# A change to a kernel

A Trainium2 kernel in Tile. Each change is traced through the code before it is run; then its result is given, and at the end why.

## The inputs

From the reference program:

~~~python
D_MODEL = 1024
BATCH = 1
SEQ = 1024
DEPTH = 1
DEC_BATCH = 8
DEC_SEQ = 8
PAST_LEN = 2048
PAGE_SIZE = 128
SB_HEADS = 8
SB_HEAD_DIM = 64
SB_WIDTH = SB_HEADS * SB_HEAD_DIM
Q_BLOCK = 128
SB_BIAS_HI = -6.0
SB_BIAS_LO = -11.0
RET_HEADS = 4
RET_QK_DIM = 128
RET_V_DIM = 256
RET_QK_WIDTH = RET_HEADS * RET_QK_DIM
RET_V_WIDTH = RET_HEADS * RET_V_DIM
RET_CHUNK = 128
ROPE_BASE = 10000.0
D_FF = 2816
NORM_EPS = 1e-6
POOL_NUM = 5
POOL_DEN = 4
IN_WIDTH = 3 * SB_WIDTH + 2 * RET_QK_WIDTH + 2 * RET_V_WIDTH + 2 * D_MODEL
kernel_name = 'stickbreak_retention_hybrid_step'
F32 = jnp.float32
_drawn_inputs = setup_inputs
def setup_inputs(seed: int = 0) -> dict:
    key = jax.random.key(seed)
    ks = jax.random.split(key, 32)
    n_pages = PAST_LEN // PAGE_SIZE
    n_used = DEC_BATCH * n_pages
    n_pool = (n_used * POOL_NUM) // POOL_DEN
    def w(k, shape, fan_in):
        return jax.random.normal(k, shape, F32) * (fan_in ** -0.5)
    def gain(k, dim):
        return 1.0 + 0.02 * jax.random.normal(k, (DEPTH, dim), F32)
    page_table = jax.random.permutation(ks[5], n_pool)[:n_used].reshape(DEC_BATCH, n_pages).astype(jnp.int32)
    sb_bias = (jnp.linspace(SB_BIAS_HI, SB_BIAS_LO, SB_HEADS, dtype=F32)[None, :]
               + 0.1 * jax.random.normal(ks[21], (DEPTH, SB_HEADS), F32))
    return {
        'x_prompt': jax.random.normal(ks[0], (BATCH, SEQ, D_MODEL), F32),
        'x_sample': jax.random.normal(ks[1], (DEC_BATCH, DEC_SEQ, D_MODEL), F32),
        'cache_k': jax.random.normal(ks[2], (DEPTH, n_pool, PAGE_SIZE, SB_HEADS, SB_HEAD_DIM), F32),
        'cache_v': jax.random.normal(ks[3], (DEPTH, n_pool, PAGE_SIZE, SB_HEADS, SB_HEAD_DIM), F32),
        'state_ret': jax.random.normal(ks[4], (DEPTH, DEC_BATCH, RET_HEADS, RET_QK_DIM, RET_V_DIM), F32),
        'page_table': page_table,
        'g_ffn1_pre': gain(ks[6], D_MODEL),
        'w_ffn1_gu': w(ks[7], (DEPTH, D_MODEL, 2 * D_FF), D_MODEL),
        'w_ffn1_down': w(ks[8], (DEPTH, D_FF, D_MODEL), D_FF),
        'g_ffn1_post': gain(ks[9], D_MODEL),
        'g_mix_pre': gain(ks[10], D_MODEL),
        'w_in': w(ks[11], (DEPTH, D_MODEL, IN_WIDTH), D_MODEL),
        'sb_bias': sb_bias,
        'ret_gn_g': gain(ks[12], RET_V_WIDTH),
        'w_sb_out': w(ks[13], (DEPTH, SB_WIDTH, D_MODEL), SB_WIDTH),
        'w_ret_out': w(ks[14], (DEPTH, RET_V_WIDTH, D_MODEL), RET_V_WIDTH),
        'w_o': w(ks[15], (DEPTH, D_MODEL, D_MODEL), D_MODEL),
        'g_mix_post': gain(ks[16], D_MODEL),
        'g_ffn2_pre': gain(ks[17], D_MODEL),
        'w_ffn2_gu': w(ks[18], (DEPTH, D_MODEL, 2 * D_FF), D_MODEL),
        'w_ffn2_down': w(ks[19], (DEPTH, D_FF, D_MODEL), D_FF),
        'g_ffn2_post': gain(ks[20], D_MODEL),
    }
def setup_inputs(seed=0):
    import zlib
    import numpy as np
    out = dict(_drawn_inputs(seed))
    spreads = {}
    factors = {'g_ffn1_post': 3.889,
     'ret_gn_g': 11.274,
     'g_mix_post': 11.009,
     'g_ffn2_pre': 19.286,
     'g_ffn2_post': 36.031,
     'cache_k': 4.668,
     'cache_v': 3.713,
     'sb_bias': 4.122,
     'w_sb_out': 3.578}
    for name, (base, spread) in spreads.items():
        noise = np.random.default_rng([zlib.crc32(name.encode()), seed]).standard_normal(out[name].shape)
        drawn = base * np.exp(spread * noise) if base else spread * noise
        out[name] = __import__('jax').numpy.asarray(drawn.astype(out[name].dtype))
    for name, factor in factors.items():
        out[name] = (out[name] * factor).astype(out[name].dtype)
    return out
~~~

## The kernel

This version passes the check below. Parts that the changes do not touch are left out, as marked.

~~~python
import math
from contextlib import ExitStack
from functools import partial
from itertools import chain
import concourse.bass as bass
import concourse.tile as tile
from concourse import mybir
from concourse._compat import with_exitstack
from concourse.masks import make_identity
F32 = mybir.dt.float32
F32R = mybir.dt.float32r
I32 = mybir.dt.int32
AF = mybir.ActivationFunctionType
ALU = mybir.AluOpType
PSUM = bass.MemoryType.PSUM
DRAM = bass.MemoryType.DRAM
P = 128
# ... lines 18 to 21 left out
TP = 1024
TD = 64
T = TP + TD
CH = [(0, 384), (384, 384), (768, 320)]
TOK = [(128 * i, min(128, T - 128 * i)) for i in range(9)]
NB = 8
# ... lines 28 to 30 left out
RH = 4
RC = 256
EPS = 1e-6
# ... lines 34 to 50 left out
class Trunk:
    def __init__(self, ctx, tc, io):
        self.ctx, self.tc, self.nc, self.io = ctx, tc, tc.nc, io
# ... lines 54 to 64 left out
    def t(self, pool, shape, tag, dtype=F32, bufs=None):
        kw = {} if bufs is None else {"bufs": bufs}
        return pool.tile(shape, dtype, tag=tag, name=self.nm(tag), **kw)
    def bank(self, tag):
        bufs = {"pa": 2, "pb": 2, "pc": 3, "pm": 1}[tag]
        return self.t(self.psum, [P, 512], tag, bufs=bufs)
    def hi(self, dst, src):
        return self.nc.scalar.activation(dst, src, AF.Copy)
    def lo(self, dst, src, hi, eng=None):
        (eng or self.nc.vector).tensor_tensor(dst, src, hi.bitcast(F32), op=ALU.subtract)
# ... lines 75 to 80 left out
        before = {}
# ... lines 82 to 93 left out
    def mm3(self, ps, wh, wl, xh, xl, first, last, more=False):
# ... lines 95 to 101 left out
    def unit(self, src, pool=None, sfx="", eng=None, raw=None):
# ... lines 103 to 125 left out
        nc, io = self.nc, self.io
# ... lines 127 to 131 left out
        self.ident = self.t(cp, [P, P], "ident")
        make_identity(nc, self.ident)
        self.ones = self.t(cp, [P, P], "ones")
# ... lines 135 to 169 left out
        io = self.io
# ... lines 171 to 182 left out
    def parts(self, u, b, src, k=slice(None), eng=None):
# ... lines 184 to 189 left out
        for b, src in zip((B11, B12, B21, B22), (q11, q12, q21, q22)):
# ... lines 191 to 256 left out
    def x_scale(self, pl, ss, at):
# ... lines 258 to 260 left out
        sv = ss.rearrange("p (j q) -> p j q", q=2)
# ... lines 262 to 283 left out
        at = [(0, P), (P, P)]
# ... lines 285 to 302 left out
        tiles = list(self.token_tiles(o0, T - o0))
# ... lines 304 to 335 left out
    def squares(self, pl, src, n, kn, ks=None, width=320):
        nc = self.nc
        for d in range(kn):
            if d == 0:
                a = self.t(pl, [P, width], "acc")
            sq = self.t(pl, [P, width], "sq", bufs=2 if width < 512 else 4) if d else a
            nc.scalar.activation(sq[:, :n], src[:, d, :n], AF.Square)
            if d:
                nc.vector.tensor_tensor(a[:, :n], a[:, :n], sq[:, :n], op=ALU.add)
        return a
# ... lines 346 to 348 left out
    def square_rows(self, pl, src, n, kn, out, width):
        nc = self.nc
        w, at = self.rows_at(n)
        for d in range(kn):
            sq = self.t(pl, [P, width], "sq", bufs=2)
# ... lines 354 to 376 left out
        w, at = self.rows_at(n)
# ... lines 378 to 384 left out
        w, at = self.rows_at(n)
        for j, o in enumerate(at):
            self.nc.tensor.matmul(out[:, o : o + w], self.ones[:w, :], dg[:w, j, :w], start=True, stop=True)
    def rstd(self, pl, a, n, kn, tag):
        out = self.bank(tag)
        with self.tc.high_priority():
            w, at = self.rows_at(n)
            self.row_sums(a, out, w, at, n)
            self.spread(self.diagonals(pl, n, kn, out), n, out)
        return out
# ... lines 395 to 472 left out
    def swiglu_hidden(self, w, u, n):
# ... lines 474 to 484 left out
        def parts(c, h):
# ... lines 486 to 509 left out
        nc.scalar.activation(p1, px[:, :n], AF.Copy)
        py = self.bank("pb")
        product(py, "S2", T2)
        tt(u2, py[:, :n], p1, op=ALU.add)
        pw = self.bank("pa")
        product(pw, "S3", T3)
        tt(p7, pw[:, :n], u2, op=ALU.add)
        pz = self.bank("pb")
        product(pz, "S1", T1)
        tt(p7, pz[:, :n], p7, op=ALU.add)
# ... lines 520 to 525 left out
        tt(c21, pw[:, :n], u2, op=ALU.add)
        tt(h1, h1, c21, op=ALU.mult)
        parts(slice(0, n), h1)
        product(pz, "S4", B22, False, True, True)
        tt(h2, pz[:, :n], u2, op=ALU.add)
        nc.scalar.activation(h2, h2, AF.Silu)
        tt(h2, h2, p7, op=ALU.mult)
        parts(slice(n, 2 * n), h2)
        yield hh, hl
    def right(self):
        yc = ExitStack()
        with self.tc.using_default_side("right"):
            y = [self.t(self.pool(f"y{p}", yc), [P, KD, 2 * n], f"y{p}") for p, (o, n) in enumerate(PASSES)]
# ... lines 539 to 550 left out
    def ffn(self, q, y, wgu, wdown, chunks, side, begin):
        nc = self.nc
        with self.fctx as ctx:
# ... lines 554 to 558 left out
            def down(p, g, dw, hid):
                o0 = PASSES[p][0]
                for o, n in chunks[p] if p or g + 2 < NF else ((0, 256), (256, 256)):
                    c = slice(o - o0, o - o0 + n)
                    for d in range(KD):
                        dd = slice(d * P, (d + 1) * P)
                        ps = self.bank("pc")
                        for j, ((wh, wl), (hh, hl)) in enumerate(zip(dw, hid)):
# ... lines 567 to 570 left out
                        else:
                            nc.vector.tensor_tensor(y[p][:, d, c], y[p][:, d, c], ps[:, :n], op=ALU.add)
            for p, (o, n) in enumerate(PASSES):
                before = None
                for g in range(0, NF, 2):
# ... lines 576 to 584 left out
                    for i, gen in enumerate(gens):
# ... lines 586 to 601 left out
                    sums = self.late_sums(q)
                before()
    def gates_out(self, specs, pool=None):
        nc, io = self.nc, self.io
        ws = [self.unit(self.cols(io["w_in"][0], cb * P), pool=pool if i > 3 else None, sfx="g" if i > 3 else "",
                        eng=nc.gpsimd if pool else None)
              for i, (cb, _, _) in enumerate(specs)]
        for c, (o, n) in enumerate(CH):
            for (wh, wl), (cb, row, silu) in zip(ws, specs):
                ps = self.bank("pa")
# ... lines 612 to 618 stand in the diff
                nc.sync.dma_start(row[:, o : o + n], g[:, :n])
                yield
    def gate_steps(self, specs, after=None):
        nc, io = self.nc, self.io
        ws = [self.unit(self.cols(io["w_in"][0], cb * P)) for cb, _, _ in specs]
        yield
        for c, (o, n) in enumerate(CH):
            for (wh, wl), (_, row, _) in zip(ws, specs):
                ps = self.bank("pa")
                for k in range(KD):
# ... lines 629 to 635 stand in the diff
            if after is not None:
                after(c)
    def fill(self, k=1, after=None):
        if after is None and len(self.marks) >= BEHIND:
            after = self.marks[-BEHIND]
        while self.tiles and len(self.live) < 2:
            gen = self.tiles.pop(0)
            next(gen)
            self.live.append(gen)
# ... lines 645 to 656 left out
    def ret_prep(self, c):
# ... lines 658 to 668 left out
        def parts():
            for k in range(KD):
                self.hi(h[:, k, :n], lf[:, k, :n])
                self.lo(l[:, k, :n], lf[:, k, :n], h[:, k, :n])
                yield
        self.prep.append(parts())
# ... lines 675 to 677 left out
    def ret_steps(self, d):
        nc, io = self.nc, self.io
        wh, wl = self.unit(self.cols(io["w_ret_out"][0], d * P), eng=nc.gpsimd)
        yield
        for c, (o, n) in enumerate(CH):
            while len(self.prep) > 2 - c:
                self.prep_step()
            ps = self.bank("pa")
            for k in range(KD):
# ... lines 687 to 693 stand in the diff
                yield
    def through(self, gen, k, other=None):
        due = 0.0
        for _ in gen:
            due += k
            self.prep_step()
            while due >= 1.0:
                due -= 1.0
                if other is None or next(other, self) is self:
                    self.fill(1)
    def prompt_sb(self):
        nc, io = self.nc, self.io
        win = io["w_in"][0]
        with ExitStack() as ctx:
# ... lines 708 to 716 left out
            nc.vector.tensor_scalar(biasn, bias, -1.0, None, op0=ALU.mult)
            lanes = (slice(0, 64), slice(64, 128))
            heads = {}
            def proj(p):
                qs = [self.t(qp, [P, TP], "qs", F32R, bufs=3) for e in range(2)]
                kh = [self.t(qp, [P, TP], "kh", F32R, bufs=3) for e in range(2)]
                kl = [self.t(qp, [P, TP], "kl", F32R, bufs=3) for e in range(2)]
# ... lines 724 to 726 left out
                def ev_q(c, o, n, ps):
                    m = min(n, TP - o)
                    for e in range(2):
                        self.hi(qs[e][lanes[e], o : o + m], ps[lanes[e], :m])
                        self.lo(qs[e][lanes[1 - e], o : o + m], ps[lanes[e], :m], qs[e][lanes[e], o : o + m])
                    if m < n:
                        nc.scalar.activation(self.qdec[:, p, :], ps[:, m:n], AF.Copy)
                def natural(src, c, o, n):
                    pt = self.bank("pc")
                    for j in range(3):
                        w = min(P, n - j * P)
                        nc.tensor.transpose(pt[:w, j * P : (j + 1) * P], src[:, j * P : j * P + w], self.ident)
                    return pt
                def out_rows(pt, c, o, n, rows_out, new):
                    st = self.t(sp, [P, 384], "nat", bufs=1)
                    w = 3 if c < 2 else 2
                    nc.scalar.activation(st[:, : w * P], pt[:, : w * P], AF.Copy)
                    dst = rows_out[0, 0].rearrange("(a q) h d -> q a (h d)", q=P)
                    nc.sync.dma_start(dst[:, o // P : o // P + w, p * P : (p + 1) * P],
                                        st[:, : w * P].rearrange("q (a x) -> q a x", x=P))
                    if c == 2:
                        nc.scalar.activation(new[:64, p * P : (p + 1) * P], pt[:64, 256:384], AF.Copy)
                    return st
                def ev_k(c, o, n, ps):
                    m = min(n, TP - o)
                    kf = self.t(sp, [P, 384], "kf", bufs=1)
                    nc.scalar.activation(kf[:, :n], ps[:, :n], AF.Copy)
                    for e in range(2):
                        a, b = lanes[e], lanes[1 - e]
                        self.hi(kh[e][a, o : o + m], ps[a, :m])
                        self.lo(kl[e][a, o : o + m], ps[a, :m], kh[e][a, o : o + m])
                        nc.gpsimd.dma_start(kh[e][b, o : o + m], kh[e][a, o : o + m])
                        nc.gpsimd.dma_start(kl[e][b, o : o + m], kl[e][a, o : o + m])
                    out_rows(natural(kf, c, o, n), c, o, n, io["k_rows_prompt"], self.knew)
                def ev_v(c, o, n, ps):
                    vf = self.t(sp, [P, 384], "kf", bufs=1)
                    nc.scalar.activation(vf[:, :n], ps[:, :n], AF.Copy)
                    pt = natural(vf, c, o, n)
                    w = 3 if c < 2 else 2
                    out_rows(pt, c, o, n, io["v_rows_prompt"], self.vnew)
                    pv = pt[:, : w * P].rearrange("q (a e d) -> q a e d", e=2, d=64)
                    a0 = o // P
                    for e in range(2):
                        self.hi(vs[e][:, a0 : a0 + w, 0:64], pv[:, :, e, :])
                        self.lo(vs[e][:, a0 : a0 + w, 64:128], pv[:, :, e, :], vs[e][:, a0 : a0 + w, 0:64])
# ... lines 772 to 774 left out
                for x, ev in enumerate((ev_q, ev_k, ev_v)):
                    nxt = self.unit(cols[x + 1]) if x < 2 else None
                    for c, (o, n) in enumerate(CH):
# ... lines 778 to 789 left out
            def head(h):
                qs, kh, kl, vs = heads.pop(h)
                for c in range(4):
                    ats = [None] * (c // 2 + 1)
                    def weights(bt, g, w, half, ats=ats):
                        if ats[g] is None:
                            ats[g] = [self.t(ap_, [P, 4, 256], "at", F32R, bufs=5) for x in range(2)]
                        tp = self.bank("pc")
                        for j in range(w):
                            nc.tensor.transpose(tp[:, j * P : (j + 1) * P], bt[:, j * P : (j + 1) * P], self.ident)
                        tv = tp[:, : w * P].rearrange("q (j x) -> q j x", x=P)
                        ah = ats[g][0][:, :w, half * P : (half + 1) * P]
                        self.hi(ah, tv)
                        self.lo(ats[g][1][:, :w, half * P : (half + 1) * P], tv, ah)
                    def values(c=c, ats=ats):
                        po = self.bank("pm")
                        last = 2 * c + 1
                        for j in range(last + 1):
                            lo = 0 if j < last else P
# ... lines 809 to 818 left out
                    for half in range(2):
# ... lines 820 to 822 left out
                        for g in range(i // 4, -1, -1):
# ... lines 824 to 831 left out
                            pt = self.t(bp, [P, 516], "pt", bufs=2)
# ... lines 833 to 864 left out
    def decode_sb(self):
        nc, io = self.nc, self.io
# ... lines 867 to 870 left out
        with ExitStack() as ctx:
# ... lines 872 to 897 left out
            qd = self.t(kp_, [P, 2, 576], "qd", F32R)
# ... lines 899 to 902 left out
            def logits(g, ats):
# ... lines 904 to 910 left out
                def stick(z, w, left, masked=None):
                    pt = self.t(dp, [P, 516], "pt", bufs=2)
# ... lines 913 to 961 left out
                def product(bt, ps, b2, j, m, kth, ktl):
# ... lines 963 to 966 left out
                    if m == 3:
                        tmp = self.t(dp, [64, 512], "ztmp", bufs=1)
                        nc.scalar.activation(tmp, ps[64:128, :], AF.Copy)
                        nc.vector.tensor_tensor(
                            bt[b2 * 64 : b2 * 64 + 64, :].rearrange("q (h x i) -> q h i x", h=2, i=2),
                            ps[0:64, :].rearrange("q (h i x) -> q h i x", h=2, i=2),
                            tmp.rearrange("q (h i x) -> q h i x", h=2, i=2), op=ALU.add)
# ... lines 974 to 979 left out
                for j in range(NG - 1, -1, -1):
                    bt = self.t(dp, [P, 512], "bt", bufs=2)
                    for b2 in range(2):
# ... lines 983 to 985 left out
                        for m in range(4):
                            tp = self.bank("pc")
                            for i in range(4):
                                nc.tensor.transpose(tp[:, i * P : (i + 1) * P],
                                                    kp[i // 2][:, (i % 2) * 512 + m * P : (i % 2) * 512 + (m + 1) * P],
                                                    self.ident)
                            kth = self.t(kp_, [P, 512], "kth", F32R, bufs=3)
                            ktl = self.t(kp_, [P, 512], "ktl", F32R, bufs=3)
                            self.hi(kth, tp)
                            self.lo(ktl, tp, kth)
# ... lines 996 to 1010 left out
            def values(g, ats):
# ... lines 1012 to 1016 left out
                for b2 in range(2):
                    po = self.bank("pm")
                    late = []
                    for j in range(NG, -1, -1):
                        for i in range(4 if j < NG else 1):
# ... lines 1022 to 1028 left out
                            self.hi(vh, src)
                            self.lo(vl, src, vh)
# ... lines 1031 to 1037 left out
                    nc.scalar.activation(tmp, po[64:128, :], AF.Copy)
                    nc.vector.tensor_tensor(od[b2 * 64 : b2 * 64 + 64, :], po[0:64, :], tmp, op=ALU.add)
                tp = self.bank("pc")
                for m in range(4):
                    nc.tensor.transpose(tp[:, m * P : (m + 1) * P], od[:, m * P : (m + 1) * P], self.ident)
                for e in range(2):
                    ln = slice(64 * e, 64 * e + 64)
                    for m in range(4):
                        src = tp[ln, m * P : (m + 1) * P].rearrange("q (b x) -> q b x", x=64)
                        src = src[:, :, (2 * m + e) * 8 : (2 * m + e) * 8 + 8]
                        dst = ost[ln, m, g * 16 : g * 16 + 16].rearrange("q (b t) -> q b t", t=8)
                        nc.vector.tensor_copy(dst, src)
# ... lines 1050 to 1072 left out
            nc.sync.dma_start(self.osT.rearrange("(m q) t -> q m t", q=P)[:, :, TP:T], ost)
    def retention(self):
        nc, io = self.nc, self.io
        win = io["w_in"][0]
        gam = [1.0 - 2.0 ** (-5 - h) for h in range(RH)]
        with ExitStack() as ctx:
            rp = self.pool("ret", ctx)
            cos = self.t(rp, [P, T], "cos")
            sin = self.t(rp, [P, T], "sin")
            nc.sync.dma_start(cos, io["c_cos"])
# ... lines 1083 to 1110 stand in the diff
                                                       self.gain["ret_gn_g"][:, gk : gk + 1], rs[:, :n],
                                                       op0=ALU.mult, op1=ALU.mult)
                    nc.vector.tensor_tensor(oc[:, :, :n], oc[:, :, :n], gs[:, :, :n], op=ALU.mult)
                    nc.sync.dma_start(self.orT[r * 256 : (r + 1) * 256, o : o + n].rearrange(
                        "(v q) t -> q v t", q=P), oc[:, :, :n])
                def ev_rope(full):
                    def ev(c, o, n, ps):
                        xs = self.t(rp, [P, 384], "rxs", bufs=2)
                        dst = full[:, o : o + n]
                        nc.scalar.activation(xs[0:64, :n], ps[64:128, :n], AF.Copy)
                        nc.scalar.activation(xs[64:128, :n], ps[0:64, :n], AF.Copy)
                        nc.vector.tensor_tensor(dst, ps[:, :n], cos[:, o : o + n], op=ALU.mult)
                        nc.vector.tensor_tensor(xs[:, :n], xs[:, :n], sin[:, o : o + n], op=ALU.mult)
                        nc.vector.tensor_tensor(dst, dst, xs[:, :n], op=ALU.add)
                    return ev
                def ev_v(vt):
                    def ev(c, o, n, ps):
                        m = min(n, TP - o)
                        vf = self.t(rp, [P, 384], "rxs", bufs=2)
                        nc.scalar.activation(vf[:, :n], ps[:, :n], AF.Copy)
                        pt = self.bank("pc")
                        for j in range(3):
                            w = min(P, n - j * P)
                            nc.tensor.transpose(pt[:w, j * P : (j + 1) * P], vf[:, j * P : j * P + w], self.ident)
                        a, w = o // P, m // P
                        pv = pt[:, : w * P].rearrange("q (a x) -> q a x", x=P)
                        dh = vh[:, a : a + w, vt * P : (vt + 1) * P]
# ... lines 1138 to 1144 stand in the diff
                for vt in range(2):
                    self.dense(self.unit(self.cols(win, 2560 + r * 256 + vt * P)), self.u, "pa", ev_v(vt))
                self.all(self.gates_out([self.g_gates[2 * r]]))
# ... lines 1148 to 1166 stand in the diff
                nc.vector.tensor_tensor(sd, pz[:64, :64], ddec, op=ALU.mult)
                qm = self.t(rp, [P, 576], "qm")
                nc.gpsimd.memset(qm, 0.0)
# ... lines 1170 to 1181 stand in the diff
                    cs = slice(m * RC, (m + 1) * RC)
                    parts = []
                    for nm_, full in (("rqh", qf), ("rkh", kf)):
                        h = self.t(rp, [P, RC], nm_, F32R, bufs=2)
                        l = self.t(rp, [P, RC], nm_ + "l", F32R, bufs=2)
                        self.hi(h, full[:, cs])
                        self.lo(l, full[:, cs], h)
                        parts.append((h, l))
                    (qh, ql), (kh, kl) = parts
                    pt = self.bank("pc")
                    kdh = self.t(rp, [P, 2, P], "kdh", F32R, bufs=2)
                    kdl = self.t(rp, [P, 2, P], "kdl", F32R, bufs=2)
                    for s in range(2):
                        nc.tensor.transpose(pt[:, s * P : (s + 1) * P],
                                            kf[:, m * RC + s * P : m * RC + (s + 1) * P], self.ident)
                        dk = rk[:, r, s : s + 1]
                        nc.scalar.activation(kdh[:, s, :], pt[:, s * P : (s + 1) * P], AF.Copy, scale=dk)
                        nc.vector.scalar_tensor_tensor(kdl[:, s, :], pt[:, s * P : (s + 1) * P], dk,
                                                       kdh[:, s, :].bitcast(F32), op0=ALU.mult, op1=ALU.subtract)
                    pz = self.bank("pb")
# ... lines 1202 to 1215 stand in the diff
                        self.hi(qdh, qd)
                        self.lo(qdl, qd, qdh)
                    po = self.bank("pb")
                    for vt in range(2):
                        vc = slice(vt * P, (vt + 1) * P)
                        out = po[:, vt * RC : (vt + 1) * RC]
                        for s in range(2):
                            a = 2 * m + s
                            cc = slice(s * RC, (s + 1) * RC)
# ... lines 1225 to 1228 left out
                    finish(po.rearrange("q (v c) -> q v c", v=2), m * RC, RC)
                    pS = self.bank("pm")
                    for s in range(2):
                        a = 2 * m + s
                        self.mm3(pS[:, :256], kdh[:, s, :], kdl[:, s, :], vh[:, a, :], vl[:, a, :], s == 0, s == 1)
                    nst = self.t(rp, [P, 256], "rst", bufs=2)
                    if m == 0:
                        nc.vector.tensor_copy(nst, pS[:, :256])
                    else:
                        nc.vector.scalar_tensor_tensor(nst, st, gam[r] ** RC, pS[:, :256], op0=ALU.mult, op1=ALU.add)
                    st = nst
                    if m < last:
                        sh = self.t(rp, [P, 256], "rsh", F32R)
                        sl = self.t(rp, [P, 256], "rsl", F32R)
                        self.hi(sh, st)
# ... lines 1244 to 1250 stand in the diff
                for vt in range(2):
                    self.last = nc.tensor.transpose(pt[:, vt * 64 : (vt + 1) * 64], on[:, vt * P : (vt + 1) * P],
                                                    self.ident[:64, :64]).ins
                finish(pt[:, :128].rearrange("q (v c) -> q v c", v=2), TP, TD)
    def mixer_in(self, ends, done):
        nc, io = self.nc, self.io
        with ExitStack() as ctx:
            self.gstage = self.pool("gst", ctx)
            self.g_gates = [(28 + d, self.grT[d * P : (d + 1) * P, :], True) for d in range(KD)]
# ... lines 1260 to 1280 left out
            with ExitStack() as ctx2:
# ... lines 1282 to 1284 left out
                self.qdec = self.t(kp, [P, 4, TD], "qdec")
# ... lines 1286 to 1291 left out
    def mixer_out(self):
        nc, io = self.nc, self.io
        mch = [(0, 512), (512, 288), (800, 288)]
        with ExitStack() as ctx:
# ... lines 1296 to 1299 left out
            mh, ml = ([self.t(m1 if c else m0, [P, KD, n], f"m{x}{c}", F32R) for c, (o, n) in enumerate(mch)]
                      for x in "hl")
            with ExitStack() as ctx2:
                op = self.pool("mo", ctx2)
                sh, sl = {}, {}
                for c, (o, n) in reversed(list(enumerate(mch))):
                    sh[c], sl[c] = (self.t(op, [P, 4, n], f"s{x}{c}", F32R) for x in "hl")
                for c, (o, n) in enumerate(mch):
                    for q in range(4):
                        raw = self.t(gp, [P, 512], "sq", bufs=4)
                        nc.sync.dma_start(raw[:, :n], self.osT[q * P : (q + 1) * P, o : o + n])
                        self.hi(sh[c][:, q, :n], raw[:, :n])
                        self.lo(sl[c][:, q, :n], raw[:, :n], sh[c][:, q, :n])
                w1 = [self.unit(io["w_sb_out"][0][:, j * 256 : (j + 1) * 256].rearrange("(k p) c -> p k c", p=P))
                      for j in range(4)]
                for c, (o, n) in enumerate(mch):
                    for d in range(KD):
                        wh, wl = w1[d // 2]
                        cc = slice((d % 2) * P, (d % 2 + 1) * P)
# ... lines 1319 to 1326 left out
                        nc.vector.tensor_tensor(g[:, :n], g[:, :n], ps[:, :n], op=ALU.mult)
                        nc.vector.tensor_tensor(m[:, :n], m[:, :n], g[:, :n], op=ALU.add)
                        self.hi(mh[c][:, d, :n], m[:, :n])
                        self.lo(ml[c][:, d, :n], m[:, :n], mh[c][:, d, :n])
# ... lines 1331 to 1334 left out
            def product(c, w, d):
# ... lines 1336 to 1341 left out
                nc.scalar.activation(y[p][:, d, o - PASSES[p][0] : o - PASSES[p][0] + n], ps[:, :n], AF.Copy)
# ... lines 1343 to 1346 left out
            self.all(self.boundary(gp, y[0], 0, 512, self.h1T, self.gain["g_mix_post"], self.gain["g_ffn2_pre"],
                                   self.h2T, lambda *x: None, ("pm", "pc"), width=512))
# ... lines 1349 to 1353 left out
    def run(self):
        nc, io = self.nc, self.io
# ... lines 1356 to 1358 left out
        def first_boundary(pool, p, o, n, emit, tags, fast=False):
            c = slice(o - PASSES[p][0], o - PASSES[p][0] + n)
# ... lines 1361 to 1425 left out
        def stages(p, o, n, tag):
# ... lines 1427 to 1429 left out
            for a in range(o, o + n, P):
# ... lines 1431 to 1433 left out
                for h in range(2):
                    ps = self.bank(tag)
                    for k in range(4):
                        nc.tensor.transpose(ps[:w, k * P : (k + 1) * P], v[:, 4 * h + k, :], self.ident)
                    nc.scalar.activation(st[:w, 4 * h : 4 * h + 4, :],
                                         ps[:w, :].rearrange("q (k c) -> q k c", c=P), AF.Copy)
                rows_out(a, w, st)
                yield
        def residual_rows(i):
            o, n = tail[i]
            for h in range(2):
                raw = ya[:, 3072 + 512 * h : 3584 + 512 * h].rearrange("p (k t) -> p k t", t=P)[:, :, :n]
                nc.sync.dma_start(raw, self.h2T[h * 512 : (h + 1) * 512, o : o + n].rearrange("(k p) t -> p k t", p=P))
                ps = self.bank("pc")
                for k in range(4):
                    nc.tensor.transpose(ps[:n, k * P : (k + 1) * P], raw[:, k, :], self.ident)
                nc.scalar.activation(h2n[i][:n, h * 512 : (h + 1) * 512], ps[:n, :], AF.Copy)
        def side2(p, i):
# ... lines 1452 to 1457 left out
            else:
                if i == 0:
                    todo["ends"] = chain.from_iterable([stages(0, o, 256, "pc") for o in (0, 256)])
# ... lines 1461 to 1470 left out
        def stages_last(pl, o, n):
            yv = y[1][:, :, o - PASSES[1][0] :]
            a = self.squares(pl, yv, n, KD)
            for d in range(KD):
                nc.scalar.activation(yv[:, d, :], yv[:, d, :], AF.Copy, scale=gain["g_ffn2_post"][:, d : d + 1])
            tp = {}
            for h in range(2):
                for i, (to, tn) in enumerate(tail):
                    tp[i, h] = self.bank((("pc", "pc", "pa"), ("pc", "pb", "pa"))[h][i])
                    for k in range(4):
                        nc.tensor.transpose(tp[i, h][:tn, k * P : (k + 1) * P],
                                            yv[:, 4 * h + k, to - o : to - o + tn], self.ident)
# ... lines 1483 to 1487 left out
            for h in range(2):
                for i, (to, tn) in enumerate(tail):
                    cols = slice(h * 512, (h + 1) * 512)
                    nc.vector.scalar_tensor_tensor(h2n[i][:tn, cols], tp[i, h][:tn, :], r[:tn, i : i + 1],
                                                   h2n[i][:tn, cols], op0=ALU.mult, op1=ALU.add)
# ... lines 1493 to 1505 left out
def _constants():
    import numpy as np
    f = np.float32
    half = 64
    freq = (10000.0 ** (-np.arange(half, dtype=np.float64) / half)).astype(f)
    pos = np.concatenate([np.arange(TP), np.tile(2048 + np.arange(8), NB)]).astype(f)
    ang = (freq[:, None] * pos[None, :]).astype(f)
    cos, sin = np.cos(ang.astype(np.float64)).astype(f), np.sin(ang.astype(np.float64)).astype(f)
    out = {"c_cos": np.concatenate([cos, cos]), "c_sin": np.concatenate([-sin, sin])}
    i = np.arange(P)
    out["c_causal"] = (i[None, :] < i[:, None]).astype(f)
    row, col = np.arange(P), np.arange(TD)
    rb, rt = row // 64, row % 8
    cb, ct = col // 8, col % 8
    out["c_decmask"] = np.stack(
        [((cb[None, :] == 2 * g + rb[:, None]) & (ct[None, :] < rt[:, None])) for g in range(4)], 1).astype(f)
    lg = np.log1p(-np.exp2(-5.0 - np.arange(RH)))
    sc = P ** -0.5
    s, c = np.arange(P), np.arange(RC)
    rdec = np.zeros((P, RH, 2, RC))
    rk = np.zeros((P, RH, 2))
    for st in range(2):
        df = c[None, :] - (st * P + s)[:, None]
        for h in range(RH):
            rdec[:, h, st] = np.where(df >= 0, np.exp(lg[h] * np.maximum(df, 0)), 0) * sc
            rk[:, h, st] = np.exp(lg[h] * (RC - 1 - st * P - s)) * sc
    out["c_rdec"] = rdec.reshape(P, RH, 2 * RC).astype(f)
# ... lines 1533 to 1545 stand in the diff
        "w_o", "g_mix_post", "g_ffn2_pre", "w_ffn2_gu", "w_ffn2_down", "g_ffn2_post"]
_OUTS = [("y_prompt", (1, 1024, 1024)), ("y_sample", (8, 8, 1024)),
         ("k_rows_prompt", (1, 1, 1024, 8, 64)), ("v_rows_prompt", (1, 1, 1024, 8, 64)),
         ("ret_state_prompt", (1, 1, 4, 128, 256)),
         ("k_rows_sample", (1, 8, 8, 8, 64)), ("v_rows_sample", (1, 8, 8, 8, 64)),
         ("ret_state_sample", (1, 8, 4, 128, 256))]
def kernel(**inputs):
    import numpy as _np
    import concourse.bacc as _bacc
    import concourse.tile as _tile
# ... lines 1556 to 1558 left out
    arrays, io = {}, {}
# ... lines 1560 to 1563 left out
        io[name] = nc.dram_tensor(f"in_{name}_dram", a.shape, _mybir.dt.from_np(a.dtype), kind="ExternalInput").ap()
    for name, shape in _OUTS:
        io[name] = nc.dram_tensor(f"out_{name}_dram", shape, F32, kind="ExternalOutput").ap()
# ... lines 1567 to 1570 left out
~~~

## The check

Each version is built for the chip and then run in the instruction-level simulator with its race detector on. The run must end, and the outputs must be finite and agree with the reference within bounds. A version can fail by a data race, a semaphore race, a deadlock, NaN or inf, wrong values, a read of memory that it has not written, or a refusal by the build. The simulator fills memory that was never written with NaN and refuses most reads of bytes that still belong to an earlier tile. Tile gives a tile its slot at its first write; tiles of one tag take their slots in the order in which the code first writes them, while other ready work may be reordered; a deadlock over slots is found when the kernel is built. The race detector takes semaphore waits and drains, with what follows from them, as order. Queue order serves between TensorE's matmuls and transposes, except in the row-tile case below; on another engine it does not order a compute instruction's write after an earlier compute instruction's read, whatever the distance. It also counts as data races, when nothing orders them, two engines on one PSUM bank and 32-partition quadrant, reads included; two matmuls from different row tiles of one tiling mode into one bank and quadrant; and two Pool instructions in which different Q7 cores both read or both write the same 16 partitions, the cores being counted from each operand's start partition. A wait on an engine's compute instruction covers its earlier compute instructions. Most reads of SBUF or PSUM bytes last written under another tensor's name are refused, padding included.

## Change 1, to the kernel above

~~~diff
--- before.py
+++ after.py
@@ -612,7 +612,7 @@
                 for k in range(KD):
                     self.mm3(ps[:, :n], wh[:, k, :], wl[:, k, :], self.u[0][c][:, k, :n], self.u[1][c][:, k, :n],
                              k == 0, k == KD - 1)
-                g = self.t(self.gstage, [P, 384], "gs", bufs=3)
+                g = self.t(self.gstage, [P, 384], "gs", bufs=2)
                 nc.scalar.activation(g[:, :n], ps[:, :n], AF.Sigmoid)
                 if silu:
                     nc.vector.tensor_tensor(g[:, :n], g[:, :n], ps[:, :n], op=ALU.mult)
@@ -629,7 +629,7 @@
                     self.mm3(ps[:, :n], wh[:, k, :], wl[:, k, :], self.u[0][c][:, k, :n], self.u[1][c][:, k, :n],
                              k == 0, k == KD - 1)
                     if k == KD - 1:
-                        g = self.t(self.gstage, [P, 384], "gs", bufs=3)
+                        g = self.t(self.gstage, [P, 384], "gs", bufs=2)
                         nc.scalar.activation(g[:, :n], ps[:, :n], AF.Sigmoid)
                         nc.sync.dma_start(row[:, o : o + n], g[:, :n])
                     yield
@@ -687,7 +687,7 @@
                 self.mm3(ps[:, :n], wh[:, k, :], wl[:, k, :], self.ro[0][c][:, k, :n], self.ro[1][c][:, k, :n],
                          k == 0, k == KD - 1)
                 if k == KD - 1:
-                    g = self.t(self.gstage, [P, 384], "gs", bufs=3)
+                    g = self.t(self.gstage, [P, 384], "gs", bufs=2)
                     nc.sync.dma_start(g[:, :n], self.gbT[d * P : (d + 1) * P, o : o + n])
                     nc.vector.tensor_tensor(g[:, :n], g[:, :n], ps[:, :n], op=ALU.mult)
                     nc.sync.dma_start(self.mrT[d * P : (d + 1) * P, o : o + n], g[:, :n])
@@ -1083,28 +1083,54 @@
             nc.sync.dma_start(sin, io["c_sin"])
             rk = self.t(rp, [P, RH, 2], "rk")
             nc.sync.dma_start(rk, io["c_rk"])
-            ddk = self.t(rp, [64, RH, NB], "ddk")
-            nc.sync.dma_start(ddk, io["c_ddk"])
             for r in range(RH):
                 rdec = self.t(rp, [P, 512], "rdec")
                 nc.sync.dma_start(rdec, io["c_rdec"][:, r, :])
                 ddec = self.t(rp, [64, 64], "ddec")
                 nc.sync.dma_start(ddec, io["c_ddec"][:, r, :])
-                rq = self.t(rp, [P, RC + TD], "rq")
+                rq = self.t(rp, [P, RC + 2 * TD], "rq")
                 nc.sync.dma_start(rq, io["c_rq"][r].partition_broadcast(P))
                 qf = self.t(rp, [P, T], "qf", bufs=2)
                 kf = self.t(rp, [P, T], "kf", bufs=2)
                 vh = self.t(rp, [P, 8, 256], "rvh", F32R)
                 vl = self.t(rp, [P, 8, 256], "rvl", F32R)
-                vdn = self.t(rp, [P, 256], "vdn")
-                nc.gpsimd.memset(vdn[64:128, :], 0.0)
+                vdn = self.t(rp, [64, 256], "vdn")
+                vxt = self.t(rp, [P, 2, 256], "vxt", F32R)
+                def under(src, parts, dst):
+                    x = self.t(rp, [P, 256], "ux", F32R)
+                    nc.gpsimd.memset(x.bitcast(F32), 0.0)
+                    xv = x.rearrange("p (b x) -> p b x", x=32)
+                    sv = src.rearrange("p (b t) -> p b t", t=8)
+                    for i, part in enumerate(parts):
+                        if part == "h":
+                            self.hi(xv[:, :, 8 * i : 8 * i + 8], sv)
+                        else:
+                            self.lo(xv[:, :, 8 * i : 8 * i + 8], sv, xv[:, :, 0:8])
+                    pt = self.bank("pc")
+                    for g in range(2):
+                        nc.tensor.transpose(pt[:, g * P : (g + 1) * P], x.bitcast(F32)[:, g * P : (g + 1) * P],
+                                            self.ident)
+                    self.hi(dst, pt[:, :256].rearrange("p (g x) -> p g x", x=P))
                 def finish(src, o, n):
                     oc = self.t(rp, [P, 2, RC], "oc", bufs=2)
                     nc.scalar.activation(oc[:, :, :n], src, AF.Copy)
                     gs = self.t(rp, [P, 2, RC], "rgs", bufs=1)
                     nc.sync.dma_start(gs[:, :, :n], self.grT[r * 256 : (r + 1) * 256, o : o + n].rearrange(
                         "(v q) t -> q v t", q=P))
-                    rs = self.rstd(rp, self.squares(rp, oc, n, 2, width=RC), n, 2, "pc")
+                    sq = self.t(rp, [P, 512], "rsc", bufs=2).rearrange("p (v c) -> p v c", v=2)[:, :, :n]
+                    nc.scalar.activation(sq, oc[:, :, :n], AF.Square)
+                    nc.vector.tensor_tensor(sq[:, 0], sq[:, 0], sq[:, 1], op=ALU.add)
+                    ah, al = (self.t(rp, [P, RC], x, F32R)[:, :n] for x in ("acch", "accl"))
+                    self.hi(ah, sq[:, 0])
+                    self.lo(al, sq[:, 0], ah)
+                    out = self.bank("pc")
+                    ones = self.ones.bitcast(F32R)
+                    nc.tensor.matmul(out[:, :n], ones, ah, start=True, stop=False)
+                    nc.tensor.matmul(out[:, :n], ones, al, start=False, stop=True)
+                    rs = sq[:, 1]
+                    nc.vector.tensor_scalar(rs, out[:, :n], 1.0 / (2 * P), EPS, op0=ALU.mult, op1=ALU.add)
+                    nc.vector.reciprocal(rs, rs)
+                    nc.scalar.activation(rs, rs, AF.Sqrt)
                     for vt in range(2):
                         gk = 2 * r + vt
                         nc.vector.scalar_tensor_tensor(oc[:, vt, :n], oc[:, vt, :n],
@@ -1138,7 +1164,8 @@
                         self.hi(dh, pv)
                         self.lo(vl[:, a : a + w, vt * P : (vt + 1) * P], pv, dh)
                         if m < n:
-                            nc.scalar.activation(vdn[:64, vt * P : (vt + 1) * P], pt[:64, 256:384], AF.Copy)
+                            nc.scalar.activation(vdn[:, vt * P : (vt + 1) * P], pt[:64, 256:384], AF.Copy)
+                            under(vf[:, m:n], "hhl", vxt[:, :, vt * P : (vt + 1) * P])
                     return ev
                 self.dense(self.unit(self.cols(win, 1536 + r * P)), self.u, "pa", ev_rope(qf))
                 self.dense(self.unit(self.cols(win, 2048 + r * P)), self.u, "pa", ev_rope(kf))
@@ -1148,19 +1175,18 @@
                 self.all(self.gates_out([self.g_gates[2 * r + 1]]))
                 def sample_states(b0):
                     s0 = self.t(rp, [P, 2, 256], "s0", bufs=2)
-                    nc.sync.dma_start(s0, io["state_ret"][0, b0 : b0 + 2, r].rearrange("b d v -> d b v"))
+                    nc.sync.dma_start(s0, io["state_ret"][0, b0 : b0 + 5 : 4, r].rearrange("b d v -> d b v"))
                     pS = self.bank("pm")
                     for j in range(2):
-                        b = b0 + j
+                        b = b0 + 4 * j
                         nc.tensor.matmul(po_s[:64, :256], qm[:, b * 64 : (b + 1) * 64], s0[:, j, :],
                                          start=False, stop=b == NB - 1)
-                        km = self.t(rp, [P, P], "km", bufs=2)
-                        nc.gpsimd.memset(km[64:128, :], 0.0)
-                        nc.vector.tensor_scalar(km[:64, :], kts, ddk[:, r, b : b + 1], None, op0=ALU.mult)
-                        nc.tensor.matmul(pS[:, j * 256 : (j + 1) * 256], km, vdn, start=True, stop=True)
+                        x = slice(32 * (b % 4), 32 * (b % 4) + 32)
+                        nc.tensor.matmul(pS[:, j * 256 : (j + 1) * 256], kxt[x, b // 4, :], vxt[x, b // 4, :],
+                                         start=True, stop=True)
                     s0f = s0.rearrange("q b v -> q (b v)")
                     nc.vector.scalar_tensor_tensor(s0f, s0f, gam[r] ** 8, pS, op0=ALU.mult, op1=ALU.add)
-                    nc.sync.dma_start(io["ret_state_sample"][0, b0 : b0 + 2, r].rearrange("b d v -> d b v"), s0)
+                    nc.sync.dma_start(io["ret_state_sample"][0, b0 : b0 + 5 : 4, r].rearrange("b d v -> d b v"), s0)
                 pz = self.bank("pb")
                 nc.tensor.matmul(pz[:64, :64], kf[:, TP:T], qf[:, TP:T], start=True, stop=True)
                 sd = self.t(rp, [64, 64], "sd")
@@ -1170,12 +1196,12 @@
                 nc.vector.tensor_tensor(qm.rearrange("q (b x) -> q b x", x=72)[:, :, 0:8],
                                         qf[:, TP:T].rearrange("q (b t) -> q b t", t=8),
                                         rq[:, RC : RC + TD].rearrange("q (b t) -> q b t", t=8), op=ALU.mult)
-                pt = self.bank("pc")
-                nc.tensor.transpose(pt[:64, :P], kf[:, TP:T], self.ident)
-                kts = self.t(rp, [64, 256], "odn")[:, :P]
-                nc.scalar.activation(kts, pt[:64, :P], AF.Copy)
+                ks = self.t(rp, [P, TD], "ks")
+                nc.vector.tensor_tensor(ks, kf[:, TP:T], rq[:, RC + TD :], op=ALU.mult)
+                kxt = self.t(rp, [P, 2, P], "kxt", F32R)
+                under(ks, "hlh", kxt)
                 po_s = self.bank("pc")
-                nc.tensor.matmul(po_s[:64, :256], sd, vdn[:64, :], start=True, stop=False)
+                nc.tensor.matmul(po_s[:64, :256], sd, vdn, start=True, stop=False)
                 st = sh = sl = None
                 last = TP // RC - 1
                 for m in range(TP // RC):
@@ -1202,14 +1228,14 @@
                     for s in range(2):
                         ks = slice(s * P, (s + 1) * P)
                         self.mm3(pz[:, s * RC : (s + 1) * RC], kh[:, ks], kl[:, ks], qh, ql, True, True)
-                    sc = self.t(rp, [P, 512], "rsc")
+                    sc = self.t(rp, [P, 512], "rsc", bufs=2)
                     nc.vector.tensor_tensor(sc, pz, rdec, op=ALU.mult)
                     sch = self.t(rp, [P, 512], "rsch", F32R)
                     scl = self.t(rp, [P, 512], "rscl", F32R)
                     self.hi(sch, sc)
                     self.lo(scl, sc, sch)
                     if m:
-                        qd = self.t(rp, [P, RC], "rqd")
+                        qd = self.t(rp, [P, 512], "rsc", bufs=2)[:, :RC]
                         nc.vector.tensor_tensor(qd, qf[:, cs], rq[:, :RC], op=ALU.mult)
                         qdh = self.t(rp, [P, RC], "rqdh", F32R)
                         qdl = self.t(rp, [P, RC], "rqdl", F32R)
@@ -1244,7 +1270,7 @@
                         self.lo(sl, st, sh)
                     else:
                         nc.sync.dma_start(io["ret_state_prompt"][0, 0, r], st)
-                    sample_states(2 * m)
+                    sample_states(m)
                 on = self.t(rp, [64, 256], "odn")
                 nc.scalar.activation(on, po_s[:64, :256], AF.Copy)
                 pt = self.bank("pc")
@@ -1533,13 +1559,12 @@
     out["c_rk"] = rk.astype(f)
     t = np.arange(TD) % 8
     b = np.arange(TD) // 8
-    out["c_rq"] = np.concatenate([np.exp(lg[:, None] * (c + 1.0)), np.exp(lg[:, None] * (t + 1.0))], 1).astype(f)
+    out["c_rq"] = np.concatenate([np.exp(lg[:, None] * (c + 1.0)), np.exp(lg[:, None] * (t + 1.0)),
+                                  np.exp(lg[:, None] * (7.0 - t)) * sc], 1).astype(f)
     df = t[None, :] - t[:, None]
     ok = (df >= 0) & (b[None, :] == b[:, None])
     out["c_ddec"] = (np.where(ok[:, None, :], np.exp(lg[None, :, None] * np.maximum(df, 0)[:, None, :]), 0)
                      * sc).astype(f)
-    out["c_ddk"] = (np.exp(lg[None, :, None] * (7.0 - t)[:, None, None])
-                    * (b[:, None] == np.arange(NB)[None, :])[:, None, :] * sc).astype(f)
     return {k: np.ascontiguousarray(v) for k, v in out.items()}
 _INS = ["x_prompt", "x_sample", "cache_k", "cache_v", "state_ret", "page_table", "g_ffn1_pre", "w_ffn1_gu",
         "w_ffn1_down", "g_ffn1_post", "g_mix_pre", "w_in", "sb_bias", "ret_gn_g", "w_sb_out", "w_ret_out",
~~~

### Trace

1. The hunks in order.
- 612, 629, 687: tag `gs` in `gstage` goes from 3 slots to 2.
- 1083: `ddk` removed; `rq` widens to 384 columns; `vdn` becomes [64, 256] and its memset goes; new `vxt`, `ux` (F32R), `under` (bank `pc`); `finish` computes the reciprocal deviation inline with tags `rsc`, `acch`, `accl` and bank `pc`.
- 1138: `ev_v` calls `under` into `vxt`.
- 1148: `sample_states` pairs batches b0 and b0+4; K=32 matmuls from `kxt`, `vxt` into `pS` (bank `pm`).
- 1170: `kts` replaced by `ks`, `kxt`.
- 1202: `sc` and `qd` share `rsc`, 2 slots.
- 1244: `sample_states(m)`.
- 1533: `c_rq` gains 64 columns; `c_ddk` removed.

2. Tag `gs`. Can two slots deadlock? Each `g` is written, optionally multiplied, and stored by a DMA with no `yield` between the `self.t` call and the store. No `g` depends on a later `g`, so tile n+2 only waits for the store of tile n.

3. `rq`. `c_rq` rows are 256 + 64 + 64 = 384 = `RC + 2 * TD`. `rq[:, RC + TD :]` is columns 320..383, holding γ^(7−t)·sc with t = column % 8. That is the removed `c_ddk` factor without its batch mask, applied along the token axis of `kf[:, TP:T]`, shape [128, 64]. Shapes agree.

4. Layout in `under`. `x` is [128, 256], viewed as 8 blocks of 32. Block b gets parts at columns 32b+0..7, 8..15, 16..23; 24..31 keep the memset zeros. The `lo` part reads `xv[:, :, 0:8]`, written at i = 0 as "h" in both "hhl" and "hlh". Transpose g takes columns 128g..128g+127, so batch b lands in half b // 4 at partitions 32(b % 4)..+31. For b = 5: half 1, partitions 32..63, matching `x = slice(32, 64)` and `kxt[x, 1, :]`. Row products are kh·vh, kl·vh, kh·vl and 0·0, the three-term split. `vxt` is written over all 128 partitions, both halves, columns 0..127 at vt = 0 and 128..255 at vt = 1, in chunk c = 2 where m = 256 < n = 320.

5. Rounding in `under`. The low parts pass through `self.hi(dst, ...)` again. They were already written under F32R, so a second copy loses at most a rounding of the small term.

6. Row tiles in `pS`. Do two matmuls from different row tiles share the bank? Trip m = 0: b = 0 and 4, both partitions 0..31. Trip 1: b = 1, 5, partitions 32..63. Trip 3: b = 3, 7, partitions 96..127. Within one `pS` the row tile is the same, which is why the pairing strides by 4. Across trips `pm` has one slot: the VectorE read `scalar_tensor_tensor(s0f, s0f, ..., pS)` waits on both matmuls, the next `pS = self.bank("pm")` (the K=128 `mm3` group) waits for that release, and the next `sample_states` tile waits on the reader of that one. Semaphores therefore separate the row tiles. Both matmuls have `start=True, stop=True` on disjoint columns; clearing bits leaves the first one's data. Start partition 96 is among the tile positions given in the Trainium skill, "TensorE: Matmul & The Clock Gate", and `kxt` and `vxt` start at the same partition.

7. Batch indices. `b0 : b0 + 5 : 4` gives {0,4}, {1,5}, {2,6}, {3,7}; for b0 = 3 the stop is 8, inside the dimension. `po_s` accumulates all eight `qm` blocks with `start=False`; `stop` falls on b = 7, the last one issued. The opening matmul has `sd` [64, 64] against `vdn` [64, 256], with `vdn` fully written by the two `ev_v` calls, so the removed memset guarded nothing still read.

8. Bank `pc`, 3 slots. `po_s` holds one through the m loop. Per trip `pt` and `out` alternate in the other two, each consumed before the next is needed. At the end `on` reads `po_s`, then `pt` and `out` are not live together: `oc` copies `pt` first. In `ev_v`, `pt` and the `pt` of `under` need two slots, with no reader of the first depending on the second.

9. Tag `rsc`, 2 slots. Trip 1 writes `sc`, `qd`, `sq` in that order. `sc` is released after `sch`, `scl`; `qd` after `qdh`, `qdl`; `sq` after the scaling of `oc`. `sq` needs the slot of `sc`, whose readers need nothing later. The next `sc` needs the slot of `qd`, likewise free. In the last `finish`, n = 64: `sq` covers columns 0..63 and 256..319, all written by the Square before any read. `rs` overwrites `sq[:, 1]` after the add has read it, a dependency on one tile. The value is sqrt(1/(sum/256 + EPS)) over 256 channels; the old `diagonals` body is left out, but the old call passed the same squares and kn = 2.

10. Operand types. `self.ones` is allocated as `self.t(cp, [P, P], "ones")`, so F32, and is now read as `self.ones.bitcast(F32R)` by a matmul. Every F32R matmul operand in the printed code is an F32R tile written by `hi` or `lo` through its F32R view; the only casts printed go from F32R to F32 for reading. The Trainium skill, "DMA: Bandwidth & Descriptors", says a float32r destination always casts, so writing float32r counts as a conversion that a bitcast does not perform. Is `ones` produced in that form? The line that fills it (135 onward) is left out; the tile's declared type makes a plain F32 write the default, and `spread` reads it as F32. The Trainium skill does not say whether the build checks the producer of a float32r operand.

11. The memset. `nc.gpsimd.memset(x.bitcast(F32), 0.0)` writes an F32R tile as F32, but `x` is read by TensorE only as F32, in transposes. `kxt` and `vxt` come from `hi`. Its Pool neighbours in `retention` are the `qm` memset and earlier memsets of `ux`, each with core k on partitions 16k..16k+15.

12. Space. New per partition: `vxt` 2048, `ux` 1024, second `rsc` 2048, `acch` and `accl` 2048, `ks` 256, `kxt` 1024, `rq` 256 = 8704 bytes. Gone: `gs` 1536, `rqd` 1024, `km` 1024, `ddk` 128, `acc` 1024, `sq` 2048 = 6784, plus the tiles of `diagonals`. Net growth is at most 1920 bytes; the total cannot be formed.

13. Weighing. Layout, indices, slots and row-tile order all close on printed lines, so races, deadlock and wrong values look unlikely. Two items stay open and both would be met at the build: the F32 `ones` cast to F32R in step 10 and the space growth in step 12. Neither is shown to fail: 1.0 needs no rounding, and no printed line refuses the cast. The riskiest new access is the K=32 pair into `pS`, closed by `b = b0 + 4 * j` with the single `pm` slot. The forecast is a pass, with a build refusal as the main alternative.

Verdict before the run: it passes the check (chance of passing: 57 in 100).

### Result

The version passed the check.

## Why change 1 passed

A near version failed with a data race:

~~~text
PsumBankConflict: PSUM bank conflict (core 0): PE WRITE(pm_1953_10999) and the earlier PE WRITE(pm_1953_10999) both use PSUM bank 7, partitions 0-31, and nothing orders them: the earlier instruction is PE instruction #6279 and engine PE is only synchronized with PE instructions through #6271. PSUM collision: two Tensor Engine matmuls from different row tiles (stationary operands at SBUF partitions 0 and 32, tiling mode 32x128) write the same PSUM bank quadrant (partitions 0-127 and 0-127) without ordering. The PE array runs different row tiles of one tiling mode concurrently; on trn2 this is NRT error 1004 (PSUM_COLLISION) at 4 or more fp32 columns per matmul and silently wrong sums at 1-2 c [cut]
~~~

From that version to this one:

~~~diff
--- before.py
+++ after.py
@@ -1176,8 +1176,8 @@
                 def sample_states(b0):
                     s0 = self.t(rp, [P, 2, 256], "s0", bufs=2)
-                    nc.sync.dma_start(s0, io["state_ret"][0, b0 : b0 + 2, r].rearrange("b d v -> d b v"))
+                    nc.sync.dma_start(s0, io["state_ret"][0, b0 : b0 + 5 : 4, r].rearrange("b d v -> d b v"))
                     pS = self.bank("pm")
                     for j in range(2):
-                        b = b0 + j
+                        b = b0 + 4 * j
                         nc.tensor.matmul(po_s[:64, :256], qm[:, b * 64 : (b + 1) * 64], s0[:, j, :],
                                          start=False, stop=b == NB - 1)
@@ -1187,5 +1187,5 @@
                     s0f = s0.rearrange("q b v -> q (b v)")
                     nc.vector.scalar_tensor_tensor(s0f, s0f, gam[r] ** 8, pS, op0=ALU.mult, op1=ALU.add)
-                    nc.sync.dma_start(io["ret_state_sample"][0, b0 : b0 + 2, r].rearrange("b d v -> d b v"), s0)
+                    nc.sync.dma_start(io["ret_state_sample"][0, b0 : b0 + 5 : 4, r].rearrange("b d v -> d b v"), s0)
                 pz = self.bank("pb")
                 nc.tensor.matmul(pz[:64, :64], kf[:, TP:T], qf[:, TP:T], start=True, stop=True)
@@ -1271,5 +1271,5 @@
                     else:
                         nc.sync.dma_start(io["ret_state_prompt"][0, 0, r], st)
-                    sample_states(2 * m)
+                    sample_states(m)
                 on = self.t(rp, [64, 256], "odn")
                 nc.scalar.activation(on, po_s[:64, :256], AF.Copy)
~~~

The most fragile place is the pair of K=32 matmuls in `sample_states`. Both write one `pS` from `self.bank("pm")`, in columns 0..255 and 256..511 of the same bank. Their operands start at partition `32 * (b % 4)`, which picks the row tile.

The rule comes from the message and from the Trainium skill, "PSUM — Partial Sum Buffer", which agree. Different row tiles of one tiling mode may not write one bank and quadrant unordered, and at 4 or more fp32 columns per matmul the chip raises error 1004. These matmuls write 256 columns each.

The near version had `b = b0 + j` with `sample_states(2 * m)`. Its first pair, b = 0 and 1, starts at partitions 0 and 32, as in the message's "SBUF partitions 0 and 32", so this is likely the pair it reports.

`b = b0 + 4 * j` keeps `b % 4` equal within one `pS`: {0,4}, {1,5}, {2,6}, {3,7}. Queue order then serves. `sample_states(m)` and the slices `b0 : b0 + 5 : 4` load and store the same batches. Across trips, the single `pm` slot passes through the VectorE reads of `pS`.

The original kernel also put two matmuls in `pS`, but `km` and `vdn` spanned all 128 partitions, so there was one row tile.

The trace in hindsight. Step 6 decided it: it found the same row tile within each `pS` and the single `pm` slot between trips.

Step 10 is false in "written by `hi` or `lo`". `kdh` comes from `nc.scalar.activation(..., scale=dk)` and `kdl` from `scalar_tensor_tensor`, both through F32R views. Step 10 is also false in saying that the only printed casts go from F32R to F32 "for reading": `nc.gpsimd.memset(x.bitcast(F32), 0.0)` in the same diff writes through such a cast, as step 11 itself notes.

Step 9 rested on the left-out `diagonals` body, step 10 on the left-out fill of `ones`, and step 11's list of Pool neighbours on the left-out body of `unit`. Step 12's sums recount correctly: 8704, 6784, 1920.

The result settles both open doubts for the build and simulator: `self.ones.bitcast(F32R)` was accepted and the space sufficed. The chip was not run.

To carry over. When a change replaces K=128 matmuls by K=32 ones sliced at different start partitions, list the start partition of every matmul that writes one PSUM tile. Within one tiling mode, bank and quadrant they must be equal or be separated by a wait or an explicit drain, even where their columns are disjoint.
